# A change to a kernel

A Trainium2 kernel in raw Bass. Each change is traced through the code before it is run; then its result is given, and at the end why.

## The inputs

From the reference program:

~~~python
D_MODEL = 1024
BATCH = 1
SEQ = 512
DEPTH = 1
ATTN_HEADS = 8
HEAD_DIM = 64
ATTN_WIDTH = ATTN_HEADS * HEAD_DIM
MOBA_BLOCK = 256
MOBA_TOPK = 3
MOBA_QCHUNK = 128
REL_BUCKETS = 32
REL_MAX_DISTANCE = 2048
GMLP_WIDTH = D_MODEL // 2
GMLP_GROUPS = 8
GMLP_GROUP_DIM = GMLP_WIDTH // GMLP_GROUPS
GMLP_CHUNK = 128
PEER_HEADS = 8
PEER_NKEYS = 128
PEER_EXPERTS = PEER_NKEYS * PEER_NKEYS
PEER_QDIM = 128
PEER_HALF = PEER_QDIM // 2
PEER_TOPK = 16
PEER_TOKCHUNK = 128
IN_WIDTH = 3 * ATTN_WIDTH + 2 * GMLP_WIDTH + 2 * D_MODEL
NORM_EPS = 1e-6
NEG_INF = -1e30
kernel_name = "hybrid_moba_gmlp_peer_block"
_drawn_inputs = setup_inputs
def setup_inputs(seed: int = 0) -> dict:
    key = jax.random.key(seed)
    ks = jax.random.split(key, 24)
    f32 = jnp.float32
    L = DEPTH
    def nrm(k, shape, scale):
        return jax.random.normal(k, shape, f32) * scale
    return {
        "x": nrm(ks[0], (BATCH, SEQ, D_MODEL), 1.0),
        "c": nrm(ks[1], (BATCH, D_MODEL), 1.0),
        "ada_w": nrm(ks[2], (L, D_MODEL, 6 * D_MODEL), 0.5 * D_MODEL ** -0.5),
        "ada_b": nrm(ks[3], (L, 6 * D_MODEL), 0.02),
        "pre_g1": 1.0 + nrm(ks[4], (L, D_MODEL), 0.02),
        "post_g1": 1.0 + nrm(ks[5], (L, D_MODEL), 0.02),
        "w_in": nrm(ks[6], (L, D_MODEL, IN_WIDTH), D_MODEL ** -0.5),
        "gmlp_ln_g": 1.0 + nrm(ks[7], (L, GMLP_WIDTH), 0.02),
        "gmlp_ln_b": nrm(ks[8], (L, GMLP_WIDTH), 0.02),
        "gmlp_w_s": nrm(ks[9], (L, GMLP_GROUPS, GMLP_CHUNK, GMLP_CHUNK), GMLP_CHUNK ** -0.5),
        "gmlp_b_s": 1.0 + nrm(ks[10], (L, GMLP_GROUPS, GMLP_CHUNK), 0.02),
        "rel_bias": nrm(ks[11], (REL_BUCKETS, ATTN_HEADS), 0.5),
        "w_branch_attn": nrm(ks[12], (L, ATTN_WIDTH, D_MODEL), ATTN_WIDTH ** -0.5),
        "w_branch_gmlp": nrm(ks[13], (L, GMLP_WIDTH, D_MODEL), GMLP_WIDTH ** -0.5),
        "w_out": nrm(ks[14], (L, D_MODEL, D_MODEL), D_MODEL ** -0.5),
        "pre_g2": 1.0 + nrm(ks[15], (L, D_MODEL), 0.02),
        "post_g2": 1.0 + nrm(ks[16], (L, D_MODEL), 0.02),
        "peer_w_query": nrm(ks[17], (L, D_MODEL, PEER_HEADS * PEER_QDIM), D_MODEL ** -0.5),
        "peer_sub_keys": nrm(ks[18], (L, 2, PEER_NKEYS, PEER_HALF), PEER_HALF ** -0.5),
        "peer_u": nrm(ks[19], (L, PEER_EXPERTS, D_MODEL), D_MODEL ** -0.5),
        "peer_v": nrm(ks[20], (L, PEER_EXPERTS, D_MODEL), D_MODEL ** -0.5),
    }
def setup_inputs(seed=0):
    import zlib
    import numpy as np
    out = dict(_drawn_inputs(seed))
    spreads = {}
    factors = {'gmlp_ln_g': 3.466, 'gmlp_ln_b': 3.648, 'gmlp_b_s': 2.87, 'post_g2': 8.0}
    for name, (base, spread) in spreads.items():
        noise = np.random.default_rng([zlib.crc32(name.encode()), seed]).standard_normal(out[name].shape)
        drawn = base * np.exp(spread * noise) if base else spread * noise
        out[name] = jnp.asarray(drawn.astype(out[name].dtype))
    for name, factor in factors.items():
        out[name] = (out[name] * factor).astype(out[name].dtype)
    return out
~~~

## The kernel

This version passes the check below. Parts that the changes do not touch are left out, as marked.

~~~python
from contextlib import ExitStack
import math
import numpy as np
import concourse.bass as bass
from concourse import mybir
P = 128
D = 1024
S = 512
NT = S // P
KD = D // P
HALF = 512
H, DH = 8, 64
AW = H * DH
GW = D // 2
G, GD = 8, 64
BUCKETS, MAX_DIST = 32, 2048
PH, NK, QD = 8, 128, 128
TOPK = 16
# ... lines 19 to 23 left out
U32 = mybir.dt.uint32
# ... lines 25 to 33 left out
GRP, XGRP = 4, 2
EXTRA = (1, 3)
PART = 3
ROWS = GRP + XGRP
DT = NT - 1
EX = P // 2
DS = DT * P - EX
STEP = 4
# ... lines 42 to 50 stand in the diff
    nf = np.maximum(n, exact).astype(np.float32)
    large = exact + (np.log(nf / np.float32(exact)) / np.float32(math.log(MAX_DIST / exact))
# ... lines 53 to 59 left out
def in_and_ada(n):
    jobs = [("in", n // 2, 2 * (n % 2) + i) for i in range(2)]
# ... lines 62 to 67 left out
    at = 4 + 2 * h if h < 4 else 8 + h
# ... lines 69 to 71 left out
JOBS = {}
for _names in (
# ... lines 74 to 81 left out
     + gates_behind(h) + [("pv", h)]],
# ... lines 83 to 95 stand in the diff
  u_exp, u_by_key, v_exp, hot, ident_in, anti_in, out):
    bias_dram = nc.dram_tensor("bias_scratch", [H, 2 * S], F32, kind="Internal").ap()
    ctx = ExitStack()
    with ctx:
        def sb(name, shape, dt=F32):
            return ctx.enter_context(nc.sbuf_tensor(name, shape, dt))
        def sem(name):
            return ctx.enter_context(nc.semaphore(name))
        base_byte = -(-nc.sbuf_base // 64) * 64
        def at(name, kb, shape, dt=F32):
            t = nc.alloc_sbuf_tensor_at(name, shape, dt, offset=base_byte + int(kb * 1024))
            return t[tuple(slice(None) for _ in shape)]
        xr = at("xr", 0, [P, NT, D])
# ... lines 109 to 117 left out
        nat = at("nat", 35.5, [P, NT, D])
        bias = at("bias", 35.5, [P, H, S])
# ... lines 120 to 125 left out
        kT = at("kT", 143.5, [P, NT, S])
# ... lines 127 to 134 left out
        gains = at("gains", 0, [P, 3, D])
        sums = at("sums", 12, [P, 2, HALF])
# ... lines 137 to 148 stand in the diff
        top = at("top", 171, [P, 2 * PH, TOPK])
        top_i = at("top_i", 172, [P, 2 * PH, TOPK], U32)
        best = at("best", 173, [P, PH, TOPK])
        shifted = at("shifted", 173.5, [P, 2, P])
# ... lines 153 to 163 stand in the diff
                    m[:, 1024:1280].rearrange("p (n k) -> p n k", n=2 * PH))
# ... lines 165 to 167 left out
        h2_hi = at("h2_hi", split_at, [P, KD, DS], F32R)
        h2_lo = at("h2_lo", split_at + 10, [P, KD, DS], F32R)
        picksT = at("picksT", 178.5, [P, 3, DS])
        h2x = at("h2x", 203.5, [P, D])
# ... lines 172 to 183 stand in the diff
        u_hi = at("u_hi", 137.5, [P, 2, KD, P], F32R)
        u_lo = at("u_lo", 145.5, [P, 2, KD, P], F32R)
# ... lines 186 to 190 left out
        u_rows = at("u_rows", 35.5, [P, ROWS, D])
        v_rows = at("v_rows", 59.5, [P, ROWS, D])
        acc_x = at("acc_x", 24, [P, D])
        fold = at("fold", 83.5, [P, 2, EX])
        y_out = at("y_out", 99.5, [P, DT, D])
# ... lines 196 to 210 left out
        one = cols(49)
        four_picks = small[:, 216:224].rearrange("p (a j) -> p a j", a=2)
# ... lines 213 to 223 left out
        banks = [ctx.enter_context(nc.psum_tensor(f"bank{i}", [P, HALF], F32)) for i in range(8)]
# ... lines 225 to 238 stand in the diff
        def multiplied(eng, *jobs):
            for b, n in last_of(jobs).items():
                eng.wait_ge(bank_full[b], n)
        def group(kind):
            return [j for j in JOBS if j[0] == kind]
        x_in = [sem(f"x_in{t}") for t in range(NT)]
# ... lines 245 to 257 left out
        merged, x_new, h2_ready, idx_ready = (sem(n) for n in ("merged", "x_new", "h2_ready", "idx_ready"))
        wq_in, expd_ready, h2_hi_done, h2_lo_done, picks_ready, hot1_act, hot2_pool, hots_dve, apart_done = (
            sem(n) for n in ("wq_in", "expd_ready", "h2_hi_done", "h2_lo_done", "picks_ready", "hot1_act",
                             "hot2_pool", "hots_dve", "apart_done"))
        w_full, w_staged, picks_copied = sem("w_full"), sem("w_staged"), sem("picks_copied")
        picked, merge_read, own_gelu_done = (
            sem(n) for n in ("picked", "merge_read", "own_gelu_done"))
        w_stored = [sem(f"w_stored{i}") for i in range(2)]
        w_slice = [sem(f"w_slice{i}") for i in range(len(SLICES))]
        u_raw_in, v_raw_in, w_row_in = ([sem(f"{n}{q}") for q in range(STEP)]
                                        for n in ("u_raw_in", "v_raw_in", "w_row_in"))
        u_hi_done, u_lo_done, v_hi_done, v_lo_done, a_full, gel_done, gated_done, g_hi_done, g_lo_done, v_done = (
# ... lines 270 to 277 stand in the diff
            for n in ("idx_u_set", "idx_v_set", "u_rows_in", "v_rows_in", "u_rows_used", "v_rows_used"))
        coef_tick, acc_tick = sem("coef_tick"), sem("acc_tick")
        chunks_summed, mods_ready = sem("chunks_summed"), sem("mods_ready")
# ... lines 281 to 287 stand in the diff
        def turn(j, q):
            return j // STEP + 1
# ... lines 290 to 315 left out
        def _(sp):
# ... lines 317 to 372 left out
                sp.dma_start(w_row[:, q], w_rows[b]).then_inc(w_row_in[q], 16)
# ... lines 374 to 399 stand in the diff
            def refill(n, q):
                b = n * STEP + q
# ... lines 402 to 410 left out
            for q in range(1, len(SLICES)):
                sp.wait_ge(w_slice[q], 16)
            with sp.Fori(1, N_STEP - 1) as n:
# ... lines 414 to 425 stand in the diff
            chain = [0]
# ... lines 427 to 430 left out
            def norm(k, t):
                pool.wait_ge(sq_ready, NORM_NO[k, t])
                link(pool.tensor_scalar(ms(k, t), sumsq(k, t), 1.0 / D, EPS, ALU.mult, ALU.add))
                pool.tensor_tensor(rstd(k, t), ms(k, t), mhalf, ALU.pow).then_inc(rstd_ready, 1)
# ... lines 435 to 450 left out
            for t in range(NT):
                pool.wait_ge(v_var, t + 1)
                link(pool.tensor_scalar(v_ms(t), mv(t)[:, 1:2], 1.0, EPS, ALU.mult, ALU.add))
# ... lines 454 to 464 stand in the diff
                pool.tensor_copy(ix[:, slots], idx_by[:, at_n, slots].rearrange("p o s -> p (o s)")).then_inc(ix_set[part], 1)
                pool.wait_ge(ix_set[part], n + 1)
                pool.nop().then_inc(pool_passed, 1)
                for s in range(part * PART, (part + 1) * PART):
                    pool.indirect_dma_start(out=rows[:, s], out_offset=None, in_=table,
                                            in_offset=bass.IndirectOffsetOnAxis(ap=ix[:, s:s + 1], axis=0))\
                        .then_inc(landed[part], 16)
            def gather_u(n, part):
# ... lines 473 to 479 stand in the diff
                    pool.nop().then_inc(pool_passed, 1)
                if not isinstance(n, int) or n:
                    pool.wait_ge(hot2_pool, n)
                    pool.nop().then_inc(pool_passed, 1)
                four = slice(token, token + 4) if isinstance(token, int) else bass.ds(token, 4)
                pool.tensor_copy(four_picks, picksT[:, 1:3, four]).then_inc(picks_copied, 1)
# ... lines 486 to 514 stand in the diff
                for part in range(2):
                    pool.wait_ge(u_rows_used[part], n + 1)
                    pool.nop().then_inc(pool_passed, 1)
                    gather_u(n + 1, part)
                for part in range(2):
                    pool.wait_ge(v_rows_used[part], n + 1)
# ... lines 521 to 528 left out
            for t in range(DT):
                pool.wait_ge(y_squared, 2 * t + 3)
                a, b = (y_sq[:, 2 * t + f:2 * t + f + 1] for f in range(2))
                link(pool.tensor_scalar(a, a, b, D * EPS, ALU.add, ALU.add))
                pool.tensor_tensor(y_rstd[:, t:t + 1], a, mhalf, ALU.pow).then_inc(y_normed, 1)
# ... lines 534 to 544 stand in the diff
                o = start(*job)
                for k, (a, b) in enumerate(pairs):
                    last = pe.matmul(o[:, :], a, b, start=(k == 0), stop=(k == len(pairs) - 1))
                full(last, *job)
            def transposes(job, blocks):
                o = start(*job)
                for k, a in enumerate(blocks):
                    last = pe.transpose(o[:, k * P:(k + 1) * P], a, ident[:, :])
                full(last, *job)
# ... lines 554 to 636 left out
            def mixer_out(t):
                stored(pe, ("mT", t, 0), ("mT", t, 1))
                for f in range(2):
                    product(("y", t, f), [(mT[:, k, t * P:(t + 1) * P], wo[f][:, k, :]) for k in range(KD)])
            mixer_out(0)
# ... lines 642 to 661 stand in the diff
                    for e in range(2):
# ... lines 663 to 705 stand in the diff
                    pe.wait_ge(gel_done, j - 1)
                o = banks[6 + r][:, 0:DS]
                for k in range(KD):
                    pe.matmul(o, u_hi[:, r, k], h2_hi[:, k], start=(k == 0), stop=False)
                    pe.matmul(o, u_hi[:, r, k], h2_lo[:, k], start=False, stop=False)
                    last = pe.matmul(o, u_lo[:, r, k], h2_hi[:, k], start=False, stop=(k == KD - 1))
# ... lines 712 to 757 left out
        def _(act):
            def quads(a, t, f):
                return a[:, 4 * f:4 * f + 4, t * P:(t + 1) * P]
            def four(o):
                return o[:, :].rearrange("p (k t) -> p k t", k=4)
# ... lines 763 to 835 left out
            def mixer_out(t):
                for f in range(2):
                    o = take(act, "y", t, f)
                    act.activation(nat[:, t, f * HALF:(f + 1) * HALF], o[:, :], ACT.Copy)\
                        .then_inc(free("y", t, f), 1)
                stored(act, ("y", t, 0), ("y", t, 1))
            sq = [NT]
            def squares_of(k, t, a, spare):
                act.wait_ge(sq_ready, sq[0])
                act.activation(spare, a, ACT.Square, accum_out=sumsq(k, t)).then_inc(sq_ready, 1)
                sq[0] += 1
            def gates_exp(t):
                act.wait_ge(picked, t + 1)
                act.activation(expd[t], shifted[:, t % 2], ACT.Exp).then_inc(expd_ready, 1)
            def x_squares(t):
                act.wait_ge(x_new, t + 1)
                squares_of(2, t, xr[:, t, :], junk2)
# ... lines 853 to 855 left out
            squares_of(1, 0, nat[:, 0, :], junk2)
            mixer_out(1)
# ... lines 858 to 872 stand in the diff
                    act.wait_ge(merge_read, 1)
                for q in range(4):
# ... lines 875 to 941 stand in the diff
            def u_high(j, q):
# ... lines 943 to 967 left out
            def own_gelu(n):
                act.wait_ge(u_rows_used[1], n + 1)
                act.activation(dots_gelu, dots, ACT.Gelu_apprx_tanh).then_inc(own_gelu_done, 1)
            u_high(0, 0)
            u_high(1, 1)
# ... lines 973 to 979 stand in the diff
                    if q == 1:
# ... lines 981 to 1002 left out
        def _(dve):
# ... lines 1004 to 1071 left out
            for q in range(4):
                o = take(dve, "mix", q)
                for e in range(2):
                    g = 2 * q + e
                    u = zu[:, :, g * GD:(g + 1) * GD]
                    ins = dve.scalar_tensor_tensor(u, o[:, e * 256:(e + 1) * 256].rearrange("p (n c) -> p n c", n=NT),
# ... lines 1078 to 1103 left out
            for t in range(NT):
                for f in range(2):
# ... lines 1106 to 1113 left out
                    dve.tensor_tensor(ga[:, t, cut], ga[:, t, cut], gg[:, t, cut], ALU.add).then_inc(merged, 1)
            dve.nop().then_inc(merge_read, 1)
            def x_step(t):
                dve.wait_ge(rstd_ready, NORM_NO[1, t])
                dve.wait_ge(x_in[t], 32)
# ... lines 1119 to 1125 stand in the diff
            ticks = [0]
            def tick(ins):
                ticks[0] += 1
                ins.then_inc(dve_tick, 1)
            def settled():
                dve.wait_ge(dve_tick, ticks[0])
            def pick(t):
                stored(dve, *[("sc", t, q) for q in range(4)])
                side = [scores[:, t % 2, n // 2, (n % 2) * NK:(n % 2 + 1) * NK] for n in range(2 * PH)]
                place, place_n, pair, top_f = places_of(t)
# ... lines 1136 to 1148 left out
                for i0, i1, nj in ((0, CORNER, TOPK), (CORNER, TOPK, CORNER)):
                    lo, n = (0, CORNER * TOPK) if i0 == 0 else (CORNER * TOPK, CANDS - CORNER * TOPK)
                    shape = [P, i1 - i0, nj]
                    for h in range(PH):
                        ins = dve.tensor_tensor(
# ... lines 1154 to 1217 left out
            def divide(t):
                dve.wait_ge(expd_ready, t + 1)
                heads = expd[t].rearrange("p (h k) -> p h k", h=PH)
                tick(dve.tensor_reduce(esum, heads, AX, ALU.add))
                settled()
                tick(dve.reciprocal(einv, esum))
                settled()
                dve.tensor_tensor(picks[t][:, 2, :].rearrange("p (h k) -> p h k", h=PH), heads,
                                  einv.unsqueeze(2).to_broadcast([P, PH, TOPK]), ALU.mult).then_inc(picks_ready, 1)
# ... lines 1227 to 1230 left out
            multiplied(dve, *group("mT"))
# ... lines 1232 to 1256 stand in the diff
                                               ALU.mult, ALU.add)
            tick(ins)
            settled()
# ... lines 1260 to 1266 stand in the diff
                    dve.wait_ge(w_full, m * 4 + (r - 3))
# ... lines 1268 to 1270 left out
                    for j in range(4 if r % 2 == 0 else 4 - POOL_ROWS):
                        token = bass.ds(m * 16 + (4 * r + j), 1)
# ... lines 1273 to 1282 stand in the diff
                dve.tensor_tensor(u_lo[:, r], u_raw[:, q], u_hi[:, r].bitcast(F32), ALU.subtract)\
# ... lines 1284 to 1302 left out
            def own(n, q):
                part = q % 2
                slots = range(part * PART, (part + 1) * PART)
                rows_in = 16 * PART
# ... lines 1307 to 1313 stand in the diff
                after_first = not isinstance(n, int) or n > 0
# ... lines 1315 to 1323 left out
                for s in slots:
# ... lines 1325 to 1337 left out
                    ins = dve.scalar_tensor_tensor(into, v_rows[:, s], coef[:, s:s + 1], into, ALU.mult, ALU.add)
                    ins.then_inc(v_rows_used[part] if s % PART == PART - 1 else acc_tick, 1)
# ... lines 1340 to 1357 stand in the diff
                    own(n, q)
# ... lines 1359 to 1363 left out
            dve.wait_ge(v_rows_used[1], N_STEP)
# ... lines 1365 to 1371 stand in the diff
                for f in range(2):
# ... lines 1373 to 1379 stand in the diff
    import concourse.bacc as bacc
    from concourse.bass_utils import run_bass_kernel_spmd
    a = np.asarray
    half = QD // 2
# ... lines 1384 to 1404 left out
~~~

## The check

Each version is built for the chip and then run in the instruction-level simulator with its race detector on. The run must end, and the outputs must be finite and agree with the reference within bounds. A version can fail by a data race, a semaphore race, a deadlock, NaN or inf, wrong values, a read of memory that it has not written, or a refusal by the build. The simulator fills memory that was never written with NaN and refuses most reads of bytes that still belong to an earlier tile.

## Change 1, to the kernel above

~~~diff
--- before.py
+++ after.py
@@ -42,9 +42,10 @@
 N_STEP = NK // STEP
 CORNER = 4
 CANDS = CORNER * TOPK + (TOPK - CORNER) * CORNER
-EARLY = 20
+EARLY = 32
+OWN, SPLIT = NT - 1, NT - 2
 POOL_ROWS = 2
-SLICES = [(0, 8), (8, 48), (48, 96), (96, NK)]
+SLICES = [(0, 8), (8, 64), (64, NK)]
 def bucket_onehot():
     n = (S - 1) - np.arange(2 * S)
     exact = BUCKETS // 2
@@ -83,13 +84,21 @@
     [(a, t, f) for t in range(NT) for f in range(2) for a in ("ba", "bg")],
     [("mT", t, f) for t in range(NT) for f in range(2)],
     [("y", t, f) for t in range(2) for f in range(2)],
-    [job for t in range(NT) for job in
+    [job for t in range(2) for job in
      [("h2T", t, f) for f in range(2)] + [("pq", t, f) for f in range(2)] + [("sc", t, q) for q in range(4)]
-     + [("y", t + 2, f) for f in range(2) if t + 2 < NT]],
-    [("kT", t) for t in range(1, NT)],
+     + [("y", t + 2, f) for f in range(2)]],
+    [("kT", 0)], [("h2T", t, f) for t in range(2, NT) for f in range(2)],
 ):
     for _n in _names:
         JOBS[_n] = len(JOBS)
+BESIDE = [job for t in range(2, NT) for job in [("pq", t, f) for f in range(2)] + [("sc", t, q) for q in range(4)]] \
+    + [("kT", t) for t in range(1, DT)]
+PLACES, _used = {}, [0] * 8
+for _job in list(JOBS) + BESIDE:
+    JOBS.setdefault(_job, len(JOBS))
+    _bank = JOBS[_job] % 8 if _job not in BESIDE else BESIDE.index(_job) % 6
+    PLACES[_job] = (_bank, _used[_bank])
+    _used[_bank] += 1
 NORMS = [(0, t) for t in range(NT)] + [(1, 0), (1, 1), (2, 0), (2, 1), (1, 2), (1, 3), (2, 2), (2, 3)]
 NORM_NO = {norm: n + 1 for n, norm in enumerate(NORMS)}
 def build(nc, x, c, ada_w, ada_b, rows_g, w_in, ln_gb, w_s, b_s, rel, w_branch, w_out, w_query, keys,
@@ -137,12 +146,12 @@
         ada_blk = at("ada_blk", 175.5, [P, 2, KD, HALF])
         gg = at("gg", 191.5, [P, NT, D])
         flipped = at("flipped", 159.5, [P, H, S])
-        h2_0 = at("h2_0", 20, [P, D])
+        h2_own = at("h2_own", 20, [P, D])
         pqT = at("pqT", 24, [P, PH, P])
         acc0 = at("acc0", 28, [P, D])
         skb = at("skb", 32, [P, 2 * NK])
         junk2 = at("junk2", 87.5, [P, D])
-        picks = [at(f"picks{t}", kb, [P, 3, P]) for t, kb in enumerate((175.5, 99.5, 101, 177))]
+        picks = [at(f"picks{t}", kb, [P, 3, P]) for t, kb in enumerate((99.5, 101, 177, 175.5))]
         h2T = at("h2T", 119.5, [P, KD, S])
         wq = at("wq", 135.5, [P, 2, KD, HALF])
         cands = at("cands", 167.5, [P, PH, CANDS])
@@ -153,11 +162,11 @@
         match = at("match", 28, [P, 4 * TOPK, TOPK])
         starts = at("starts", 102.5, [P, P])
         expd = [at(f"expd{e}", kb, [P, P]) for e, kb in enumerate((91.5, 103, 108.5, 109))]
-        h2 = at("h2", 175.5, [P, NT, D])
+        h2 = [at(f"h2_{t}", kb, [P, D]) for t, kb in enumerate((183.5, 187.5, 183.5))] + [h2_own]
         scores = at("scores", 191.5, [P, 2, PH, 2 * NK])
         early, late = (at(f"lists{e}", kb, [P, 1280]) for e, kb in enumerate((92, 103.5)))
         def places_of(t):
-            m = early if t < 2 else late
+            m = early if t == 0 else late
             return (m[:, 0:384].bitcast(U32).rearrange("p (n h k) -> p n h k", n=3, h=PH),
                     m[:, 384:768].rearrange("p (n h k) -> p n (h k)", n=3, h=PH),
                     m[:, 768:1024].rearrange("p (a s) -> p a s", a=2),
@@ -172,12 +181,14 @@
         idx_by = at("idx_by", 182.25, [P, NK // GRP, ROWS], U32)
         ex_picks = at("ex_picks", 183, [P, 2, EX])
         gate_by = at("gate_by", 175.5, [P, NK // GRP, ROWS])
-        apart = at("apart", 32, [P, 4, P])
+        first_hot1 = [at(f"first_hot1_{r}", kb, [P, 4, P]) for r, kb in enumerate((109.5, 111.5))]
+        first_hot2 = [at(f"first_hot2_{r}", kb, [P, 4, P]) for r, kb in enumerate((113.5, 115.5))]
+        apart = at("apart", 117.5, [P, 4, P])
         hot1 = [at(f"hot1_{r}", kb, [P, 4, P]) for r, kb in enumerate((163.5, 165.5, 167.5, 169.5))]
         hot2 = [at(f"hot2_{r}", kb, [P, 4, P]) for r, kb in enumerate((24, 26, 171.5, 32))]
         lane_i = at("lane_i", 174.5, [P, P], mybir.dt.int32)
         lane = at("lane", 175, [P, P])
-        staged = [at("staged0", 35.5, [P, NK, P]), at("staged1", 99.5, [P, NK, P])]
+        staged = [at("staged0", 35.5, [P, NK, P]), at("staged1", 99.5, [P, NK, P]), at("staged2", 67.5, [P, NK, EX])]
         u_raw = at("u_raw", 99.5, [P, STEP, KD, P])
         v_raw = at("v_raw", 115.5, [P, STEP, D])
         w_row = at("w_row", 131.5, [P, STEP, DS])
@@ -225,14 +236,14 @@
         bank_full = [sem(f"bank_full{i}") for i in range(8)]
         bank_free = [sem(f"bank_free{i}") for i in range(8)]
         def bank(*job):
-            return banks[JOBS[job] % 8]
+            return banks[PLACES[job][0]]
         def take(eng, *job):
-            eng.wait_ge(bank_full[JOBS[job] % 8], JOBS[job] // 8 + 1)
+            eng.wait_ge(bank_full[PLACES[job][0]], PLACES[job][1] + 1)
             return bank(*job)
         def free(*job):
-            return bank_free[JOBS[job] % 8]
+            return bank_free[PLACES[job][0]]
         def last_of(jobs):
-            return {n % 8: n // 8 + 1 for n in sorted(JOBS[job] for job in jobs)}
+            return {PLACES[job][0]: PLACES[job][1] + 1 for job in sorted(jobs, key=JOBS.get)}
         def stored(eng, *jobs):
             for b, n in last_of(jobs).items():
                 eng.wait_ge(bank_free[b], n)
@@ -270,8 +281,7 @@
             sem(n) for n in ("u_hi_done", "u_lo_done", "v_hi_done", "v_lo_done", "a_full", "gel_done",
                              "gated_done", "g_hi_done", "g_lo_done", "v_done"))
         y_full, y_squared, y_normed = sem("y_full"), sem("y_squared"), sem("y_normed")
-        h2x_out, h2x_in, ex_ready, ex_in, ex_placed = (
-            sem(n) for n in ("h2x_out", "h2x_in", "ex_ready", "ex_in", "ex_placed"))
+        h2x_in, ex_ready, ex_in, ex_placed = (sem(n) for n in ("h2x_in", "ex_ready", "ex_in", "ex_placed"))
         fold_ready, parts_copied, folded = sem("fold_ready"), sem("parts_copied"), sem("folded")
         idx_u_set, idx_v_set, u_rows_in, v_rows_in, u_rows_used, v_rows_used = (
             [sem(f"{n}{part}") for part in range(ROWS // PART)]
@@ -281,7 +291,6 @@
         out_ready, out_stored = sem("out_ready"), sem("out_stored")
         dve_tick, pool_passed, scores_read = sem("dve_tick"), sem("pool_passed"), sem("scores_read")
         w_dram = nc.dram_tensor("w_scratch", [P, NK, DS], F32, kind="Internal").ap()
-        h2x_dram = nc.dram_tensor("h2x_scratch", [EX, D], F32, kind="Internal").ap()
         DS_GROUPS = P // 4
         ALL_GROUPS = DS // 4
         v_rows_by = v_exp.rearrange("(i b) d -> b i d", b=NK)
@@ -374,26 +383,23 @@
             def store_gates(t, lo, hi, signal):
                 sp.wait_ge(w_staged, min(DS_GROUPS * (t + 1), ALL_GROUPS))
                 n = min(P, DS - t * P)
-                sp.dma_start(w_dram[:, lo:hi, t * P:t * P + n], staged[t % 2][:, lo:hi, 0:n]).then_inc(signal, 16)
-            sp.wait_ge(h2_ready, NT)
-            sp.dma_start(h2x_dram, h2[EX:P, NT - 1]).then_inc(h2x_out, 16)
-            sp.wait_ge(h2x_out, 16)
+                sp.dma_start(w_dram[:, lo:hi, t * P:t * P + n], staged[t][:, lo:hi, 0:n]).then_inc(signal, 16)
             sp.wait_ge(scores_read, NT)
             for half in range(2):
-                sp.dma_start(h2x[half * EX:(half + 1) * EX], h2x_dram).then_inc(h2x_in, 16)
-            sp.wait_ge(picks_ready, NT)
+                sp.dma_start(h2x[half * EX:(half + 1) * EX], h2[SPLIT][EX:P]).then_inc(h2x_in, 16)
+            sp.wait_ge(picks_ready, SPLIT + 1)
             sp.wait_ge(ex_ready, 1)
             for half in range(2):
                 rows, cut = slice(half * EX, (half + 1) * EX), slice(half * EX, (half + 1) * EX)
                 sp.dma_start(ex_picks[rows, 0], starts[EX:P, cut]).then_inc(ex_in, 16)
-                sp.dma_start(ex_picks[rows, 1], picks[NT - 1][EX:P, 2, cut]).then_inc(ex_in, 16)
+                sp.dma_start(ex_picks[rows, 1], picks[SPLIT][EX:P, 2, cut]).then_inc(ex_in, 16)
             store_gates(0, 0, NK, w_stored[0])
             store_gates(1, 0, NK, w_stored[1])
+            store_gates(2, *SLICES[0], w_slice[0])
             sp.wait_ge(w_stored[1], 16)
             for q in range(STEP):
                 load_experts(q, q)
             sp.wait_ge(w_stored[0], 16)
-            store_gates(2, *SLICES[0], w_slice[0])
             sp.wait_ge(w_slice[0], 16)
             for q in range(STEP):
                 load_gates(q, q)
@@ -414,12 +420,12 @@
                 for q in range(STEP):
                     refill(n, q)
             sp.wait_ge(out_ready, 1)
-            sp.dma_start(out[0, 0:P, :], acc0).then_inc(out_stored, 16)
+            sp.dma_start(out[0, OWN * P:(OWN + 1) * P, :], acc0).then_inc(out_stored, 16)
             for t in range(DT):
                 for f in range(2):
                     half = slice(f * HALF, (f + 1) * HALF)
                     sp.wait_ge(out_ready, 2 * t + f + 2)
-                    sp.dma_start(out[0, (t + 1) * P:(t + 2) * P, half], y_out[:, t, half]).then_inc(out_stored, 16)
+                    sp.dma_start(out[0, t * P:(t + 1) * P, half], y_out[:, t, half]).then_inc(out_stored, 16)
             sp.wait_ge(out_stored, 16 * (2 * DT + 1))
         @block.gpsimd
         def _(pool):
@@ -454,11 +460,13 @@
                 pool.tensor_tensor(v_rstd(t), v_ms(t), mhalf, ALU.pow).then_inc(v_rs, 1)
             multiplied(pool, *group("ba"))
             pool.dma_start(skb, keys).then_inc(keys_in, 16)
-            for k, t in NORMS[NT:3 * NT]:
+            for k, t in NORMS[NT:2 * NT]:
                 norm(k, t)
             pool.memset(one, 1.0).then_inc(pool_const, 1)
             link(pool.iota(lane_i, pattern=[[1, P]], base=0, channel_multiplier=0))
             pool.tensor_copy(lane, lane_i).then_inc(pool_const, 1)
+            for k, t in NORMS[2 * NT:3 * NT]:
+                norm(k, t)
             def gather(n, part, table, rows, ix, ix_set, landed):
                 slots = slice(part * PART, (part + 1) * PART)
                 at_n = slice(n, n + 1) if isinstance(n, int) else bass.ds(n, 1)
@@ -473,7 +481,7 @@
                 gather(n, part, u_exp, u_rows, idx_u, idx_u_set, u_rows_in)
             def gather_v(n, part):
                 gather(n, part, v_exp, v_rows, idx_v, idx_v_set, v_rows_in)
-            def gate_rows(n, g, r, token, some):
+            def gate_rows(n, g, to, token, some):
                 slots = 2 if len(some) == 4 else 4
                 if not isinstance(g, int) or g >= 2:
                     pool.wait_ge(w_full, g - (slots - 1))
@@ -486,29 +494,26 @@
                 pool.wait_ge(picks_copied, n + 1)
                 pool.nop().then_inc(pool_passed, 1)
                 for j in some:
-                    ins = pool.tensor_scalar(hot2[r][:, j], lane, four_picks[:, 0, j:j + 1], four_picks[:, 1, j:j + 1],
+                    ins = pool.tensor_scalar(to[:, j], lane, four_picks[:, 0, j:j + 1], four_picks[:, 1, j:j + 1],
                                              ALU.is_equal, ALU.mult)
                 ins.then_inc(hot2_pool, 1)
             pool.wait_ge(pool_const, 2)
-            stored(pool, ("kT", 1))
-            for g in range(2):
-                gate_rows(g, g, g, 4 * g, range(4))
-            with pool.Fori(1, EARLY // 2) as m:
-                for r in range(2):
-                    gate_rows(m * 2 + r, m * 2 + r, r, m * 8 + 4 * r, range(4))
-            stored(pool, ("kT", 2), ("kT", 3))
-            pool.wait_ge(hot1_act, EARLY)
+            stored(pool, ("kT", 0))
+            pool.wait_ge(h2_ready, NT)
+            for g in range(EARLY):
+                gate_rows(g, g, first_hot2[g % 2], 4 * g, range(4))
+            stored(pool, ("kT", 1), ("kT", 2))
             with pool.Fori(EARLY // 4, ALL_GROUPS // 4) as m:
-                for e in range(2):
-                    gate_rows(m * 2 + (EARLY // 2 + e), m * 4 + (2 * e + 1), 2 * e + 1, m * 16 + (8 * e + 4),
+                for n in range(2):
+                    gate_rows(m * 2 + (EARLY // 2 + n), m * 4 + (2 * n + 1), hot2[2 * n + 1], m * 16 + (8 * n + 4),
                               range(4 - POOL_ROWS, 4))
             multiplied(pool, *group("h2T"))
             pool.wait_ge(idx_ready, 1)
+            pool.wait_ge(w_stored[0], 16)
+            for part in range(2):
+                gather_u(0, part)
             pool.wait_ge(w_slice[0], 16)
             pool.wait_ge(w_slice[1], 16)
-            for part in range(2):
-                gather_u(0, part)
-            pool.wait_ge(w_slice[2], 16)
             for part in range(2):
                 gather_v(0, part)
             def next_rows(n):
@@ -534,11 +539,11 @@
         @block.tensor
         def _(pe):
             def start(*job):
-                if JOBS[job] >= 8:
-                    pe.wait_ge(free(*job), JOBS[job] // 8)
+                if PLACES[job][1]:
+                    pe.wait_ge(free(*job), PLACES[job][1])
                 return bank(*job)
             def full(last, *job):
-                last.then_inc(bank_full[JOBS[job] % 8], 1)
+                last.then_inc(bank_full[PLACES[job][0]], 1)
             def arrived(*block):
                 return landed(pe, *block)
             def product(job, pairs):
@@ -642,20 +647,19 @@
             mixer_out(1)
             pe.wait_ge(wq_in, 32)
             pe.wait_ge(keys_in, 16)
-            for t in range(NT):
-                cut = slice(t * P, (t + 1) * P)
+            def h2_across(t):
                 pe.wait_ge(h2_ready, t + 1)
                 for f in range(2):
-                    rows = h2_0 if t == 0 else h2[:, t]
-                    transposes(("h2T", t, f), [rows[:, (4 * f + k) * P:(4 * f + k + 1) * P] for k in range(4)])
-                stored(pe, ("h2T", t, 0), ("h2T", t, 1))
-                for f in range(2):
-                    o = start("pq", t, f)
-                    for j in range(4):
-                        for k in range(KD):
-                            last = pe.matmul(o[:, j * P:(j + 1) * P], wq[:, f, k, j * P:(j + 1) * P], h2T[:, k, cut],
-                                             start=(k == 0), stop=(k == KD - 1))
+                    transposes(("h2T", t, f), [h2[t][:, (4 * f + k) * P:(4 * f + k + 1) * P] for k in range(4)])
+            def query(t, n):
+                f, j = n // 4, n % 4
+                o = start("pq", t, f) if j == 0 else bank("pq", t, f)
+                for k in range(KD):
+                    last = pe.matmul(o[:, j * P:(j + 1) * P], wq[:, f, k, j * P:(j + 1) * P],
+                                     h2T[:, k, t * P:(t + 1) * P], start=(k == 0), stop=(k == KD - 1))
+                if j == 3:
                     full(last, "pq", t, f)
+            def match_keys(t):
                 stored(pe, ("pq", t, 0), ("pq", t, 1))
                 for q in range(4):
                     o = start("sc", t, q)
@@ -663,43 +667,50 @@
                         last = pe.matmul(o[:, e * 256:(e + 1) * 256], pqT[:, 2 * q + e, :], skb,
                                          start=True, stop=True)
                     full(last, "sc", t, q)
-                if t + 2 < NT:
-                    mixer_out(t + 2)
             def picks_across(t):
                 pe.wait_ge(picks_ready, t + 1)
                 transposes(("kT", t), [picks[t][:, a, :] for a in range(3)])
-            picks_across(1)
-            stored(pe, *[j for j in JOBS if JOBS[j] >= JOBS["kT", 1] - 7 and j not in (("kT", 2), ("kT", 3))])
-            def spread(g, place, share):
-                r = place % 2
-                if share is None:
-                    pe.wait_ge(hot1_act, g + 1)
-                    pe.wait_ge(hot2_pool, g + 1)
-                else:
-                    pe.wait_ge(hots_dve, g - (EARLY - 1))
-                    if r == 1:
-                        pe.wait_ge(hot2_pool, share + 1)
+            for t in range(2):
+                h2_across(t)
+                stored(pe, ("h2T", t, 0), ("h2T", t, 1))
+                for n in range(PH):
+                    query(t, n)
+                match_keys(t)
+                mixer_out(t + 2)
+            picks_across(0)
+            h2_across(2)
+            h2_across(3)
+            stored(pe, *[j for j in JOBS if j not in BESIDE and JOBS[j] >= JOBS["h2T", 3, 1] - 7])
+            def spread(g, place, ones, gates):
                 if isinstance(g, int):
                     if g >= 2:
                         pe.wait_ge(w_staged, g - 1)
                 else:
                     pe.wait_ge(w_staged, g - 1)
                 for j in range(4):
-                    last = pe.matmul(banks[6 + r][:, j * P:(j + 1) * P], hot1[place][:, j], hot2[place][:, j],
+                    last = pe.matmul(banks[6 + place % 2][:, j * P:(j + 1) * P], ones[:, j], gates[:, j],
                                      start=True, stop=True)
                 last.then_inc(w_full, 1)
-            for g in range(2):
-                spread(g, g, None)
-            with pe.Fori(1, EARLY // 2) as m:
-                for r in range(2):
-                    spread(m * 2 + r, r, None)
+            for g in range(EARLY):
+                pe.wait_ge(hot1_act, g + 1)
+                pe.wait_ge(hot2_pool, g + 1)
+                spread(g, g, first_hot1[g % 2], first_hot2[g % 2])
+                t, n = 2 + g // (PH + 1), g % (PH + 1)
+                if t < NT:
+                    if n < PH:
+                        query(t, n)
+                    else:
+                        match_keys(t)
             pe.wait_ge(w_staged, EARLY)
+            picks_across(1)
             picks_across(2)
-            picks_across(3)
-            stored(pe, ("kT", 2), ("kT", 3))
+            stored(pe, ("kT", 1), ("kT", 2))
             with pe.Fori(EARLY // 4, ALL_GROUPS // 4) as m:
                 for q in range(4):
-                    spread(m * 4 + q, q, m * 2 + (EARLY // 2 + q // 2))
+                    pe.wait_ge(hots_dve, m * 4 + (q - (EARLY - 1)))
+                    if q % 2 == 1:
+                        pe.wait_ge(hot2_pool, m * 2 + (EARLY // 2 + q // 2 + 1))
+                    spread(m * 4 + q, q, hot1[q], hot2[q])
             def first(j, r):
                 pe.wait_ge(u_lo_done, j + 1)
                 if not isinstance(j, int) or j >= 2:
@@ -858,15 +869,16 @@
             squares_of(1, 1, nat[:, 1, :], junk2)
             x_squares(0)
             x_squares(1)
-            for t in range(NT):
+            def h2_across(t):
                 for f in range(2):
                     o = take(act, "h2T", t, f)
                     act.activation(quads(h2T, t, f), four(o), ACT.Copy).then_inc(free("h2T", t, f), 1)
-                if t:
+            def query(t, f):
+                if t and f == 0:
                     multiplied(act, *[("sc", t - 1, q) for q in range(4)])
-                for f in range(2):
-                    o = take(act, "pq", t, f)
-                    act.activation(pqT[:, 4 * f:4 * f + 4, :], four(o), ACT.Copy).then_inc(free("pq", t, f), 1)
+                o = take(act, "pq", t, f)
+                act.activation(pqT[:, 4 * f:4 * f + 4, :], four(o), ACT.Copy).then_inc(free("pq", t, f), 1)
+            def match_keys(t):
                 if t >= 2:
                     act.wait_ge(scores_read, t - 1)
                 else:
@@ -875,67 +887,75 @@
                     o = take(act, "sc", t, q)
                     act.activation(scores[:, t % 2, 2 * q:2 * q + 2, :], o[:, :].rearrange("p (e k) -> p e k", e=2),
                                    ACT.Copy).then_inc(free("sc", t, q), 1)
-                if t + 2 < NT:
-                    mixer_out(t + 2)
-                    squares_of(1, t + 2, nat[:, t + 2, :], junk2)
-                if t in (1, 2):
-                    gates_exp(t - 1)
-                if 2 <= t + 1 < NT:
-                    x_squares(t + 1)
             def picks_across(t):
                 o = take(act, "kT", t)
-                n = min(P, DS - (t - 1) * P)
-                act.activation(picksT[:, :, (t - 1) * P:(t - 1) * P + n],
-                               o[:, 0:3 * P].rearrange("p (a t) -> p a t", a=3)[:, :, 0:n], ACT.Copy).then_inc(free("kT", t), 1)
+                n = min(P, DS - t * P)
+                act.activation(picksT[:, :, t * P:t * P + n],
+                               o[:, 0:3 * P].rearrange("p (a t) -> p a t", a=3)[:, :, 0:n], ACT.Copy)\
+                    .then_inc(free("kT", t), 1)
+            for t in range(2):
+                h2_across(t)
+                query(t, 0)
+                query(t, 1)
+                match_keys(t)
+                mixer_out(t + 2)
+                squares_of(1, t + 2, nat[:, t + 2, :], junk2)
+            x_squares(2)
+            gates_exp(0)
+            x_squares(3)
+            picks_across(0)
+            h2_across(2)
+            h2_across(3)
             def stage(g, r, t, at_token):
                 act.wait_ge(w_full, g + 1)
                 o = banks[6 + r][:, :].rearrange("p (t b) -> p b t", t=4)
                 tokens = slice(at_token, at_token + 4) if isinstance(at_token, int) else bass.ds(at_token, 4)
-                act.activation(staged[t % 2][:, :, tokens], o, ACT.Copy).then_inc(w_staged, 1)
+                act.activation(staged[t][:, :, tokens], o, ACT.Copy).then_inc(w_staged, 1)
             def stages(t, lo, hi):
                 with act.Fori(lo, hi) as m:
                     for r in range(2):
                         stage(m * 2 + (t * DS_GROUPS + r), r, t, m * 8 + 4 * r)
-            def first_hots(g, r, token):
-                if not isinstance(g, int) or g >= 2:
+            def first_hots(g):
+                r = g % 2
+                if g >= 2:
                     act.wait_ge(w_full, g - 1)
-                if not isinstance(g, int) or g >= 1:
+                if g >= 1:
                     act.wait_ge(hot1_act, g)
                 for j in range(4):
-                    at_t = slice(token + j, token + j + 1) if isinstance(token, int) else bass.ds(token + j, 1)
+                    at_t = slice(4 * g + j, 4 * g + j + 1)
                     ins = act.activation(apart[:, j], lane, ACT.Abs, bias=picksT[:, 0, at_t], scale=-1.0)
                 ins.then_inc(apart_done, 1)
                 act.wait_ge(apart_done, g + 1)
-                act.activation(hot1[r], apart, ACT.Relu, bias=one, scale=-1.0).then_inc(hot1_act, 1)
-            def hots_and_stages(lo, hi):
-                with act.Fori(lo, hi) as m:
-                    for r in range(2):
-                        stage(m * 2 + (r - 2), r, 0, m * 8 + (4 * r - 8))
-                        first_hots(m * 2 + r, r, m * 8 + 4 * r)
-            picks_across(1)
+                act.activation(first_hot1[r], apart, ACT.Relu, bias=one, scale=-1.0).then_inc(hot1_act, 1)
             act.wait_ge(h2_ready, NT)
             act.wait_ge(sq_ready, sq[0])
             multiplied(act, *group("y"))
             act.wait_ge(pool_const, 2)
-            multiplied(act, *group("sc"))
-            stored(act, ("kT", 1))
-            first_hots(0, 0, 0)
-            first_hots(1, 1, 4)
-            hots_and_stages(1, EARLY // 4)
-            gates_exp(2)
-            multiplied(act, *group("h2T"))
-            act.wait_ge(h2x_out, 16)
-            act.activation(h2_hi, h2T[:, :, P:P + DS], ACT.Copy).then_inc(h2_hi_done, 1)
-            hots_and_stages(EARLY // 4, EARLY // 2)
-            for r in range(2):
-                stage(EARLY - 2 + r, r, 0, 4 * (EARLY - 2 + r))
+            stored(act, ("kT", 0))
+            first_hots(0)
+            first_hots(1)
+            for g in range(EARLY):
+                stage(g, g % 2, 0, 4 * g)
+                if g + 2 < EARLY:
+                    first_hots(g + 2)
+                t, n = 2 + g // (PH + 1), g % (PH + 1)
+                if t < NT and n in (3, 7):
+                    query(t, n // 4)
+                elif t < NT and n == PH:
+                    match_keys(t)
+                if g == 14:
+                    gates_exp(1)
+                if g == 26:
+                    gates_exp(2)
+            act.wait_ge(h2x_in, 32)
+            act.activation(h2_hi, h2T[:, :, 0:DS], ACT.Copy).then_inc(h2_hi_done, 1)
             gates_exp(3)
+            picks_across(1)
             picks_across(2)
-            picks_across(3)
-            stages(0, EARLY // 2, DS_GROUPS // 2)
+            act.wait_ge(picks_ready, NT)
             act.wait_ge(h2_lo_done, 1)
-            multiplied(act, ("kT", 2), *group("pq"))
             act.wait_ge(ex_in, 64)
+            multiplied(act, ("kT", 1), *group("pq"))
             stages(1, 0, DS_GROUPS // 2)
             act.wait_ge(w_stored[0], 16)
             stages(2, 0, (ALL_GROUPS - 2 * DS_GROUPS) // 2)
@@ -973,7 +993,8 @@
             v_high(0, 0)
             for q in range(STEP):
                 block_step(q, q)
-            own_gelu(0)
+                if q == 1:
+                    own_gelu(0)
             with act.Fori(1, N_STEP - 1) as n:
                 for q in range(STEP):
                     block_step(n * STEP + q, q)
@@ -1119,7 +1140,7 @@
                 link(dve.scalar_tensor_tensor(nat[:, t, :], nat[:, t, :], rstd(1, t), mod(2), ALU.mult, ALU.mult))
                 dve.tensor_tensor(xr[:, t, :], xr[:, t, :], nat[:, t, :], ALU.add).then_inc(x_new, 1)
             def h2_step(t):
-                rows = h2_0 if t == 0 else h2[:, t]
+                rows = h2[t]
                 dve.wait_ge(rstd_ready, NORM_NO[2, t])
                 link(dve.scalar_tensor_tensor(rows, xr[:, t, :], rstd(2, t), mod(4), ALU.mult, ALU.mult))
                 dve.tensor_tensor(rows, rows, mod(3), ALU.add).then_inc(h2_ready, 1)
@@ -1232,25 +1253,27 @@
             dve.wait_ge(h2_ready, 2)
             tick(dve.tensor_copy(iota_f, iota_i))
             pick(0)
+            x_step(2)
+            x_step(3)
             divide(0)
-            for t in range(2, NT):
-                x_step(t)
-                h2_step(t)
-                pick(t - 1)
-                if t == 2:
-                    divide(1)
-            pick(NT - 1)
+            multiplied(dve, ("h2T", 0, 0), ("h2T", 0, 1))
+            h2_step(2)
+            h2_step(3)
+            pick(1)
+            pick(2)
+            divide(1)
+            pick(3)
             divide(2)
+            tick(dve.scalar_tensor_tensor(starts.bitcast(U32), picks[SPLIT][:, 0, :], float(NK), picks[SPLIT][:, 1, :],
+                                          ALU.mult, ALU.add))
+            settled()
+            dve.nop().then_inc(ex_ready, 1)
             dve.wait_ge(h2_hi_done, 1)
-            dve.tensor_tensor(h2_lo, h2T[:, :, P:P + DS], h2_hi.bitcast(F32), ALU.subtract).then_inc(h2_lo_done, 1)
+            dve.tensor_tensor(h2_lo, h2T[:, :, 0:DS], h2_hi.bitcast(F32), ALU.subtract).then_inc(h2_lo_done, 1)
             divide(3)
             link(dve.memset(acc0, 0.0))
             dve.wait_ge(picks_ready, NT)
-            tick(dve.scalar_tensor_tensor(starts.bitcast(U32), picks[NT - 1][:, 0, :], float(NK), picks[NT - 1][:, 1, :],
-                                          ALU.mult, ALU.add))
-            settled()
-            dve.nop().then_inc(ex_ready, 1)
-            by_four = [a.rearrange("p (n s) -> p n s", s=GRP) for a in (picks[0][:, 0], picks[0][:, 1], picks[0][:, 2])]
+            by_four = [picks[OWN][:, a].rearrange("p (n s) -> p n s", s=GRP) for a in range(3)]
             mine = (slice(0, 3, 2), slice(0, 2)), (slice(4, 6), slice(2, 4))
             for to, of in mine:
                 ins = dve.scalar_tensor_tensor(idx_by[:, :, to], by_four[0][:, :, of], float(NK), by_four[1][:, :, of],
@@ -1260,7 +1283,11 @@
             for to, of in mine:
                 ins = dve.tensor_copy(gate_by[:, :, to], by_four[2][:, :, of])
             ins.then_inc(ex_placed, 1)
-            stored(dve, ("kT", 2), ("kT", 3))
+            dve.wait_ge(ex_in, 64)
+            by_two = [ex_picks[:, a].rearrange("p (n s) -> p n s", s=XGRP) for a in range(2)]
+            dve.tensor_copy(gate_by[:, :, 1:4:2], by_two[1]).then_inc(ex_placed, 1)
+            dve.tensor_copy(idx_by[:, :, 1:4:2], by_two[0].bitcast(U32)).then_inc(idx_ready, 1)
+            stored(dve, ("kT", 1), ("kT", 2))
             dve.wait_ge(pool_const, 2)
             with dve.Fori(EARLY // 4, ALL_GROUPS // 4) as m:
                 for r in range(4):
@@ -1273,10 +1300,6 @@
                         ins = dve.tensor_scalar(hot2[r][:, j], lane, picksT[:, 1, token], picksT[:, 2, token],
                                                 ALU.is_equal, ALU.mult)
                     ins.then_inc(hots_dve, 1)
-            dve.wait_ge(ex_in, 64)
-            by_two = [ex_picks[:, a].rearrange("p (n s) -> p n s", s=XGRP) for a in range(2)]
-            dve.tensor_copy(gate_by[:, :, 1:4:2], by_two[1]).then_inc(ex_placed, 1)
-            dve.tensor_copy(idx_by[:, :, 1:4:2], by_two[0].bitcast(U32)).then_inc(idx_ready, 1)
             def u_low(j, q):
                 r = q % 2
                 dve.wait_ge(u_hi_done, j + 1)
@@ -1307,7 +1330,7 @@
                 if q < 2:
                     dve.wait_ge(u_rows_in[part], n * rows_in + rows_in)
                     for s in slots:
-                        ins = dve.scalar_tensor_tensor(u_rows[:, s], u_rows[:, s], 1.0, h2x if s in EXTRA else h2_0,
+                        ins = dve.scalar_tensor_tensor(u_rows[:, s], u_rows[:, s], 1.0, h2x if s in EXTRA else h2_own,
                                                        ALU.mult, ALU.mult, accum_out=dots[:, s:s + 1])
                     ins.then_inc(u_rows_used[part], 1)
                     return
@@ -1340,18 +1363,18 @@
             u_low(0, 0)
             u_low(1, 1)
             v_low(0, 0)
+            dve.wait_ge(h2x_in, 32)
+            dve.wait_ge(ex_placed, 2)
+            dve.wait_ge(w_full, ALL_GROUPS)
+            dve.memset(acc_x, 0.0).then_inc(ex_placed, 1)
             for q in range(STEP):
                 block_step(q, q)
+                own(0, q)
                 next_values(q, q)
-            dve.wait_ge(h2x_in, 32)
-            dve.wait_ge(ex_placed, 2)
-            dve.memset(acc_x, 0.0).then_inc(ex_placed, 1)
             dve.wait_ge(w_slice[len(SLICES) - 1], 16)
             two = ident.rearrange("p (t a) -> p t a", a=2)
             dve.tensor_tensor(fold[:, 0], two[:, :, 0], two[:, :, 1], ALU.add)
             dve.tensor_tensor(fold[:, 1], ident[:, 0:EX], ident[:, EX:P], ALU.add).then_inc(fold_ready, 1)
-            for q in range(STEP):
-                own(0, q)
             with dve.Fori(1, N_STEP - 1) as n:
                 for q in range(STEP):
                     block_step(n * STEP + q, q)
@@ -1365,7 +1388,7 @@
             dve.wait_ge(y_normed, 1)
             r = y_rstd[:, DT:DT + 1]
             link(dve.scalar_tensor_tensor(acc0, acc0, r, gate2, ALU.mult, ALU.mult))
-            dve.tensor_tensor(acc0, xr[:, 0, :], acc0, ALU.add).then_inc(out_ready, 1)
+            dve.tensor_tensor(acc0, xr[:, OWN, :], acc0, ALU.add).then_inc(out_ready, 1)
             for t in range(DT):
                 r = y_rstd[:, t:t + 1]
                 dve.wait_ge(y_normed, t + 2)
@@ -1373,7 +1396,7 @@
                     half = slice(f * HALF, (f + 1) * HALF)
                     link(dve.scalar_tensor_tensor(y_out[:, t, half], y_bank(t, f), r, gate2[:, half],
                                                   ALU.mult, ALU.mult))
-                    dve.tensor_tensor(y_out[:, t, half], xr[:, t + 1, half], y_out[:, t, half], ALU.add)\
+                    dve.tensor_tensor(y_out[:, t, half], xr[:, t, half], y_out[:, t, half], ALU.add)\
                         .then_inc(out_ready, 1)
 def kernel(x, c, ada_w, ada_b, pre_g1, post_g1, w_in, gmlp_ln_g, gmlp_ln_b, gmlp_w_s, gmlp_b_s, rel_bias,
            w_branch_attn, w_branch_gmlp, w_out, pre_g2, post_g2, peer_w_query, peer_sub_keys, peer_u, peer_v):
~~~

### Trace

1. Hunks in order.
   - Constants: `EARLY` 20→32, `OWN`=3, `SPLIT`=2, three `SLICES`.
   - `JOBS` reordered, with `BESIDE` and `PLACES` (bank, use).
   - Addresses: `h2_own` 20; `picks` permuted; `h2` list at 183.5, 187.5, 183.5; `late` for t≥1; `first_hot1/2`, `apart` at 109.5..119.5; `staged2` at 67.5.
   - `bank/take/free/last_of/start/full` use `PLACES`.
   - `h2x_out` and `h2x_dram` dropped; SP reads `h2[SPLIT]`.
   - SP stores and output rows reordered.
   - Pool: `lane` earlier; unrolled early rows; gathers earlier.
   - PE: queries of tiles 2, 3 between early spreads.
   - ACT: the same weave; `own_gelu(0)` at q==1.
   - DVE: x and h2 steps, picks, `starts`, ex placing and `own(0,q)` moved; tile indices shifted.

2. Banks. Does PE issue order equal `PLACES` order? The tail of `JOBS` is, for t=0,1: h2T, pq, sc, y(t+2), then kT0, h2T 2, h2T 3. PE issues exactly that. `BESIDE` gives pq/sc of t=2 banks 0..5, t=3 banks 0..5, kT1 bank 0, kT2 bank 1. PE runs pq2, sc2, pq3, sc3, kT1, kT2, so the counts match. Banks 6 and 7 belong to `spread`; the `stored(pe, ...)` over the last eight ordinary jobs covers every bank once, so both are free first.

3. The weave, by hand.
   - ACT emits hots 0 and 1, then `stage(0)` (w_full≥1) and `first_hots(2)` (w_full≥1, hot1_act≥2). PE g=2 needs hot1_act 3, hot2_pool 3, w_staged 1, and all arrive.
   - g=3: PE ends pq(2,0) after its spread; ACT takes it after `stage(3)`. g=7 likewise.
   - g=8: PE `match_keys(2)` needs pq(2,1) stored, which ACT does at its g=7. ACT g=8 needs w_full 9, issued before that match.
   - g=9..17 repeats for t=3. ACT `query(3,0)` waits on sc(2), protecting `pqT`; `match_keys(3)` waits scores_read≥2, from `pick(1)`.
   - g=31 closes with w_staged 32.

4. Could `gates_exp` stall the weave? g=14 needs picked 2: `pick(1)` needs only sc(1) and the h2 steps. g=26 needs picked 3: `pick(2)` needs sc(2) from g=8, and stands before `divide(1)`. `pick(3)` follows `divide(1)`, which needs the exp at g=14. No cycle appears.

5. Earlier DVE/ACT order. ACT squares run (1,2), (1,3), (2,2), (2,3), equal to `NORMS`. `x_squares(2)` needs `x_step(2)`, after `pick(0)`. `divide(0)` needs `gates_exp(0)`, which ACT reaches after `x_squares(2)`; `x_squares(3)` needs `x_step(3)`, before `divide(0)`. PE kT0 then needs picks_ready 1. All advance.

6. `h2` reuse: h2_2 overwrites h2_0 at 183.5. `multiplied(dve, ("h2T", 0, 0), ("h2T", 0, 1))` closes that for PE. The SP source `h2[SPLIT][EX:P]` is intact until `h2_hi`. `split_at` is not printed; ACT waits h2x_in 32, which follows scores_read 4, so either the h2 or the score region may lie under it.

7. `shifted[t % 2]`: `pick(2)` rewrites slot 0 after `divide(0)` waited expd_ready 1; `pick(3)` rewrites slot 1 after `divide(1)`. Both earlier exps have read.

8. `late` (103.5..108.5) now serves `pick(1)`, and hots occupy 109.5..119.5. If `mT` or `wo` lie there, are they done? `pick(1)` follows `x_step(3)`, hence y(3). ACT has `multiplied(act, *group("y"))`; Pool waits h2_ready 4. `picks[0]` at 99.5 is written during `pick(0)`, earlier than `picks[1]` was written there. The tensors of that area are in left-out lines. The operands of y(3) are likely not there.

9. `staged0` (35.5..99.5) from g=0 covers nat, junk2, expd0 and early lists. ACT's h2_ready 4 follows `x_step(3)`, `pick(0)` and `divide(0)` on the in-order DVE; sq_ready covers junk2.

10. `staged1` (99.5..163.5) covers picks0/1, `starts`, late, expd, the first hots, h2T and wq. ACT waits picks_ready 4, h2_lo_done, ex_in 64, kT1 and pq. kT1 follows every early spread on PE. That covers each reader.

11. `starts` reads `picks[2]`, written in `pick(2)`; `divide(2)` waits on a tick of a later DVE instruction. SP reads it after ex_ready and picks_ready 3. `divide(3)` is still behind h2_hi_done, which needs h2x_in, which needs only scores_read 4. No loop.

12. `gate_by` (175.5..176.25) overlies `picks[3]` planes 0 and 1; `idx_by` is computed from them first, and plane 2 is at 176.5. kT no longer reads tile 3. `ex_picks` ends at 183.5, where h2_2 begins; `picksT` 178.5 + 3.75 = 182.25, where `idx_by` begins.

13. Late groups: m=8..19 gives g=32..79. Pool counts m*2+16+n = 32.., PE waits 33 at q=1, and hots_dve waits 1 at q=0: consistent. hot2[1] over pqT and hot2[3] over skb are written after kT1 and kT2, later than every match on PE.

14. `staged2` (67.5..99.5, 256 B per key) starts after w_stored[0]. `u_rows` 35.5..59.5 needs only w_stored[0]. `v_rows` ends at 83.5, which is 16 KiB into `staged2`, or 64 keys: exactly slices 0 and 1, and both are awaited. `fold` at 83.5 awaits the last slice. `acc_x` at 24..28 overlies hot2[0] and hot2[1]; the added `w_full` 80 wait closes it.

15. `own(0,q)` now sits between `block_step(q,q)` and `next_values(q,q)`. `own(0,1)` raises u_rows_used[1]; ACT's `own_gelu(0)` after q==1 matches it. `own(0,2)` needs `gather_v`, hence w_slice[1]. Would SP store slice 1 only after a refill needing `next_values(2,2)`? That would be a cycle, but SP lines 402 to 410 are left out, so the order is undecided. Nothing printed shows the bad order.

16. Outputs: OWN row 3 from acc0, rows 0..2 from `y_out` with `xr[:, t]`; h2T and picksT run 0..320, and tile 2's upper half goes to the extra rows. The mapping is consistent.

17. No printed line yields a fault. The riskiest new accesses are `v_rows` beside `staged2`, closed by `pool.wait_ge(w_slice[1], 16)`, and the moved `own(0, q)`, whose remaining hazard would be a deadlock in unseen SP order. The forecast is a pass.

Verdict before the run: it passes the check (chance of passing: 75 in 100).

### Result

The version passed the check. It also gave the right result on a Trainium2 chip.

## Why change 1 passed

A near version read memory that it had not written, or went out of bounds:

~~~text
RuntimeError: Attempt to read data for sbuf tensor wq_90 (id: 47) accessed memory that's potentially conflicting with
  - h2_2_104 (line 115, 
~~~

From that version to this one (the hunks that bear on the fault; 3 others are left out):

~~~diff
--- before.py
+++ after.py
@@ -163,5 +163,5 @@
         starts = at("starts", 102.5, [P, P])
         expd = [at(f"expd{e}", kb, [P, P]) for e, kb in enumerate((91.5, 103, 108.5, 109))]
-        h2 = [at(f"h2_{t}", kb, [P, D]) for t, kb in enumerate((183.5, 187.5, 151.5))] + [h2_own]
+        h2 = [at(f"h2_{t}", kb, [P, D]) for t, kb in enumerate((183.5, 187.5, 183.5))] + [h2_own]
         scores = at("scores", 191.5, [P, 2, PH, 2 * NK])
         early, late = (at(f"lists{e}", kb, [P, 1280]) for e, kb in enumerate((92, 103.5)))
@@ -182,6 +182,7 @@
         ex_picks = at("ex_picks", 183, [P, 2, EX])
         gate_by = at("gate_by", 175.5, [P, NK // GRP, ROWS])
-        apart = at("apart", 157.5, [P, 4, P])
-        first_hot2 = [at(f"first_hot2_{r}", kb, [P, 4, P]) for r, kb in enumerate((159.5, 161.5))]
+        first_hot1 = [at(f"first_hot1_{r}", kb, [P, 4, P]) for r, kb in enumerate((109.5, 111.5))]
+        first_hot2 = [at(f"first_hot2_{r}", kb, [P, 4, P]) for r, kb in enumerate((113.5, 115.5))]
+        apart = at("apart", 117.5, [P, 4, P])
         hot1 = [at(f"hot1_{r}", kb, [P, 4, P]) for r, kb in enumerate((163.5, 165.5, 167.5, 169.5))]
         hot2 = [at(f"hot2_{r}", kb, [P, 4, P]) for r, kb in enumerate((24, 26, 171.5, 32))]
@@ -694,5 +695,5 @@
                 pe.wait_ge(hot1_act, g + 1)
                 pe.wait_ge(hot2_pool, g + 1)
-                spread(g, g, hot1[g % 2], first_hot2[g % 2])
+                spread(g, g, first_hot1[g % 2], first_hot2[g % 2])
                 t, n = 2 + g // (PH + 1), g % (PH + 1)
                 if t < NT:
@@ -926,5 +927,5 @@
                 ins.then_inc(apart_done, 1)
                 act.wait_ge(apart_done, g + 1)
-                act.activation(hot1[r], apart, ACT.Relu, bias=one, scale=-1.0).then_inc(hot1_act, 1)
+                act.activation(first_hot1[r], apart, ACT.Relu, bias=one, scale=-1.0).then_inc(hot1_act, 1)
             act.wait_ge(h2_ready, NT)
             act.wait_ge(sq_ready, sq[0])
@@ -1257,4 +1257,5 @@
             x_step(3)
             divide(0)
+            multiplied(dve, ("h2T", 0, 0), ("h2T", 0, 1))
             h2_step(2)
             h2_step(3)
~~~

The query matmuls of tiles 2 and 3 now run between the early spreads, so `wq` must live longer. It starts at 135.5 and holds 2·8·512·4 bytes = 32 KiB, so it ends at 167.5.

The near version placed `h2_2` at 151.5, so its four KiB lay inside `wq`, from 16 KiB past its start. `h2_step(2)` writes it, and PE must transpose it before `query(2, n)` can read `wq`. The message names exactly that pair, `wq` and `h2_2`. That version's `apart` (157.5), `first_hot2` (159.5, 161.5) and early `hot1` (163.5, 165.5) also lay inside `wq`. They would be further conflicts; not run separately.

The passing version puts the early hot buffers and `apart` at 109.5 to 119.5, just below `h2T` (119.5 to 135.5). It gives `h2_2` the slot of `h2_0` at 183.5, and `multiplied(dve, ("h2T", 0, 0), ("h2T", 0, 1))` makes DVE wait until PE has transposed the old rows. The later `hot1[0]` and `hot1[1]`, still inside `wq`, are written only after `stored(dve, ("kT", 1), ("kT", 2))`, and PE issues those transposes after all queries.

The deciding rule comes from the check and its message: bytes still read under one name may not be taken by another.

The trace in hindsight. The forecast was right. Step 6 decided most: it closed the shared slot at 183.5 with the DVE wait. Steps 10 and 13 put `staged1` and the late groups behind the queries, but no step stated the extent of `wq` or compared `h2_2` and the early buffers with it; the near version broke at `h2_2`. 

Step 6 (`split_at`), step 8 (the area of `mT` and `wo`) and step 15 (SP order of slices and refills) rested on left-out lines. The pass settles the build and simulator doubts there, including the feared SP cycle; the chip run gave the right result too.

To carry over. When reads of a buffer are moved later to overlap other work, compute its byte range and compare it with every buffer first written before the last moved read. Where a slot is reused, find the wait on the old rows' last reader.
